# A change to a kernel

A Trainium2 kernel in Tile for eight cores. Each change is traced through the code before it is run; then its result is given, and at the end why.

## The inputs

From the reference program:

~~~python
D_MODEL = 1024
BATCH = 1
SEQ = 256
DEPTH = 2
CTX_LEN = 256
GRID_W = 64
EPS = 1e-6
N_HEADS = 8
HEAD_DIM = 64
V_DIM = 2 * HEAD_DIM
Q_WIDTH = N_HEADS * 2 * HEAD_DIM
K_WIDTH = N_HEADS * 2 * HEAD_DIM
V_WIDTH = N_HEADS * V_DIM
ATTN_WIDTH = V_WIDTH
Q_BLOCK = 128
ROPE_THETA = 10000.0
AXIS_DIM = HEAD_DIM // 2
ROPE_PAIRS = AXIS_DIM // 2
POOL_WINDOWS = (2, 4, 8, 16)
POOL_GROUPS = len(POOL_WINDOWS)
POOL_WIDTH = 512
POOL_GROUP_DIM = POOL_WIDTH // POOL_GROUPS
N_BRANCHES = 2
OFF_POOL = 0
OFF_Q = OFF_POOL + POOL_WIDTH
OFF_K = OFF_Q + Q_WIDTH
OFF_V = OFF_K + K_WIDTH
OFF_G = OFF_V + V_WIDTH
IN_WIDTH = OFF_G + N_BRANCHES * D_MODEL
D_FF = 2752
N_EXPERTS = 8
TOP_K = 2
D_FF_EXPERT = 1408
N_DENSE = (DEPTH + 1) // 2
N_MOE = DEPTH // 2
kernel_name = "hybrid_pool_diffattn_moe_dit"
_drawn_inputs = setup_float32
def setup_float32(seed: int = 0) -> dict:
    key = jax.random.key(0)
    ks = iter(jax.random.split(key, 32))
    def nrm(shape, scale):
        return jax.random.normal(next(ks), shape, jnp.float32) * scale
    D = D_MODEL
    return {
        "x": nrm((BATCH, SEQ, D), 1.0),
        "c": nrm((BATCH, D), 1.0),
        "ctx": nrm((BATCH, CTX_LEN, D), 1.0),
        "c_ctx": nrm((D,), 1.0),
        "w_mod": nrm((DEPTH, D, 6 * D), 0.5 * D ** -0.5),
        "b_mod": nrm((DEPTH, 6 * D), 0.02),
        "norm1_g": 1.0 + nrm((DEPTH, D), 0.02),
        "norm2_g": 1.0 + nrm((DEPTH, D), 0.02),
        "w_in": nrm((DEPTH, D, IN_WIDTH), D ** -0.5),
        "pool_w": nrm((DEPTH, POOL_GROUPS, POOL_GROUP_DIM, POOL_GROUP_DIM), POOL_GROUP_DIM ** -0.5),
        "pool_scale": 1.0 + nrm((DEPTH, POOL_WIDTH), 0.1),
        "lam_q1": nrm((DEPTH, HEAD_DIM), 0.1),
        "lam_k1": nrm((DEPTH, HEAD_DIM), 0.1),
        "lam_q2": nrm((DEPTH, HEAD_DIM), 0.1),
        "lam_k2": nrm((DEPTH, HEAD_DIM), 0.1),
        "subln_g": 1.0 + nrm((DEPTH, V_DIM), 0.02),
        "w_pool_proj": nrm((DEPTH, POOL_WIDTH, D), POOL_WIDTH ** -0.5),
        "w_attn_proj": nrm((DEPTH, ATTN_WIDTH, D), ATTN_WIDTH ** -0.5),
        "w_out": nrm((DEPTH, D, D), D ** -0.5),
        "ffn_w1": nrm((N_DENSE, D, D_FF), D ** -0.5),
        "ffn_w3": nrm((N_DENSE, D, D_FF), D ** -0.5),
        "ffn_w2": nrm((N_DENSE, D_FF, D), D_FF ** -0.5),
        "router_w": nrm((N_MOE, D, N_EXPERTS), D ** -0.5),
        "moe_w1": nrm((N_MOE, N_EXPERTS, D, D_FF_EXPERT), D ** -0.5),
        "moe_w3": nrm((N_MOE, N_EXPERTS, D, D_FF_EXPERT), D ** -0.5),
        "moe_w2": nrm((N_MOE, N_EXPERTS, D_FF_EXPERT, D), D_FF_EXPERT ** -0.5),
        "final_g": 1.0 + nrm((D,), 0.02),
    }
def setup_float32(seed=0):
    import zlib
    import numpy as np
    out = dict(_drawn_inputs(seed))
    spreads = {}
    factors = {'norm1_g': 5.57,
     'norm2_g': 3.097,
     'lam_q1': 5.113,
     'lam_k1': 5.009,
     'lam_q2': 5.644,
     'lam_k2': 5.085,
     'subln_g': 7.727,
     'final_g': 2.796}
    for name, (base, spread) in spreads.items():
        noise = np.random.default_rng([zlib.crc32(name.encode()), seed]).standard_normal(out[name].shape)
        drawn = base * np.exp(spread * noise) if base else spread * noise
        out[name] = __import__('jax').numpy.asarray(drawn.astype(out[name].dtype))
    for name, factor in factors.items():
        out[name] = (out[name] * factor).astype(out[name].dtype)
    return out
def setup_inputs():
    return {k: jnp.asarray(v).astype(jnp.bfloat16) for k, v in setup_float32(0).items()}
~~~

## The kernel

This version passes the check below. Parts that the changes do not touch are left out, as marked.

~~~python
import math
import ml_dtypes
import numpy as np
import concourse.bass as bass
import concourse.tile as tile
from concourse import mybir
AF = mybir.ActivationFunctionType
ALU = mybir.AluOpType
AX = mybir.AxisListType
BF = mybir.dt.bfloat16
F32 = mybir.dt.float32
HF = mybir.dt.float16
FR = mybir.dt.float32r
EPS = 1e-6
ALL = ("core_a", "core_b", "hbm")
GROUPS = [list(range(8))]
def input_shard_spec():
    col3 = (None, None, ALL)
    return {
        "w_mod": (None, ALL, None),
        "c": (None, ALL),
        "c_ctx": (ALL,),
# ... lines 23 to 32 left out
def _tables():
# ... lines 34 to 46 left out
    for p in range(128):
        ax, half, pair = (p // 32) % 2, (p // 16) % 2, p % 16
        ang = pos[ax] * inv[pair]
        c[p] = np.cos(ang)
        s[p] = np.sin(ang) * (1.0 if half == 0 else -1.0)
    t["ropec"], t["ropes"] = c, s
    oh = np.zeros((8, 128, 8), np.float32)
# ... lines 54 to 56 left out
    bp = np.zeros((4, 256, 256), np.float32)
    for g, w in enumerate((2, 4, 8, 16)):
        for q in range(256):
            lo, hi = max(0, q - w // 2), min(256, q + w // 2)
            bp[g, lo:hi, q] = 1.0 / (hi - lo)
            bp[g, q, q] -= 1.0
# ... lines 63 to 66 left out
class _Plan:
    XLAT = 2.6
    def __init__(self, issue):
        self.eng = {"pe": 0.0, "dve": 0.0, "act": 0.0, "pool": 0.0}
        self.cur, self.cure = 0.0, ""
        self.tasks, self.ev = [], {}
        self.banks, self.xs = [], []
        self.groups, self.chunks, self.done_ev = [], [], None
        self.dma_free, self.hold, self.last, self.lastt = 0.0, 0.0, None, 0.0
        self.issue = issue
    def op(self, e, c, inst):
        st = max(self.eng[e], self.cur + (0.12 if self.cure != e else 0.0))
        self.eng[e] = st + c
        self.cur, self.cure = st + c, e
        self.last, self.lastt = inst, max(self.lastt, st)
        while self.feed():
            pass
    def exchange(self, us):
        self.hold = max(self.hold, self.cur + 1.0)
        self.dma_free = max(self.dma_free, self.cur + 0.8) + us
        self.cur, self.cure = max(self.cur + 1.1 + us, self.dma_free + 0.6), ""
    def quiet(self, us):
        self.hold = max(self.hold, self.cur + us)
    def fork(self, t):
        self.save = (self.cur, self.cure)
        self.cur, self.cure = t, "pe"
    def join(self):
        r = self.cur
        self.cur, self.cure = self.save
        return r
    def add(self, gen, prio, name=None, after=()):
        self.tasks.append({"g": gen, "p": prio, "t": self.cur, "n": name, "w": tuple(after) or None, "e": ""})
    def free(self, *ps):
        self.banks += [(self.cur, p) for p in ps]
    def freex(self, x):
        self.xs.append((self.cur, x))
    def ready(self, k):
        w = k["w"]
        if w is None:
            return k["t"]
        if isinstance(w, int):
            return max(k["t"], self.banks[w - 1][0]) if len(self.banks) >= w else None
        if w == "x4":
            return max(k["t"], self.xs[0][0]) if self.xs else None
        w = (w,) if isinstance(w, str) else w
        if any(n not in self.ev for n in w):
            return None
        return max([k["t"]] + [self.ev[n] for n in w])
    def feed(self, force=False):
        if not self.chunks:
            for i, (name, conds, fn) in enumerate(self.groups):
                if all(c in self.ev for c in conds):
                    self.groups.pop(i)
                    self.chunks, self.done_ev = list(fn()), name
                    break
        if not self.chunks:
            return False
        if not force and self.lastt < max(self.dma_free - 0.9, self.hold):
            return False
        us = 0.0
        for dst, s in self.chunks.pop(0):
            self.issue(dst, s, self.last)
            n = 2.0
            for v in s.shape:
                n *= v
            us += n / 330e3 * (2 if s.shape[-1] < 256 else 1)
        self.dma_free = max(self.dma_free, self.lastt + 0.1) + us
        if not self.chunks:
            self.ev[self.done_ev] = self.dma_free + 1.8
        return True
    def fill(self, until):
        n = min(7, int(0.5 * (until - self.eng["pe"]) / 0.27))
        for _ in range(n if n >= 2 else 0):
            self.cur, self.cure = self.eng["pe"], "pe"
            self.warm()
    def run(self):
        while self.tasks:
            best = None
            for k in self.tasks:
                r = self.ready(k)
                if r is None:
                    continue
                key = max(r, self.eng["pe"] - 0.4) + 0.4 * k["p"]
                if best is None or key < best[0]:
                    best = (key, r, k)
            if best is None:
                if not self.feed(True):
                    raise RuntimeError("plan stuck: " + str([(k["n"], k["w"]) for k in self.tasks]))
                continue
            _, r, k = best
            self.fill(r)
            w, val = k["w"], None
            if isinstance(w, int):
                val = [self.banks.pop(0)[1] for _ in range(w)]
            elif w == "x4":
# ... lines 162 to 166 left out
            except StopIteration:
                self.tasks.remove(k)
                if k["n"]:
                    self.ev[k["n"]] = self.cur
class _Eng:
    def __init__(self, plan, eng, name):
        self._p, self._e, self._n = plan, eng, name
    def __getattr__(self, nm):
        f = getattr(self._e, nm)
        def g(*a, **k):
            r = f(*a, **k)
            size = 1
            for key in ("out", "in_", "in0", "rhs"):
                if key in k:
# ... lines 181 to 183 left out
                    size = max(size, n)
            if self._n == "pe":
                ap = k["rhs"]
                n = 1
# ... lines 188 to 196 left out
            elif self._n == "act":
                c = 0.06 + size * 0.00085 + (0.09 if "accum_out" in k else 0)
            else:
                half = nm in ("tensor_scalar", "tensor_copy") and all(k[q].dtype in (BF, HF) for q in ("out", "in0", "in_") if q in k)
                c = 0.06 + size * (0.0005 if half else 0.00105)
            self._p.op(self._n, c, r)
            return r
        return g
def kernel(tc, ins, outs):
# ... lines 206 to 209 left out
    with ExitStack() as st:
        W = st.enter_context(tc.sbuf_pool(name="wts", bufs=1))
        A = st.enter_context(tc.sbuf_pool(name="act", bufs=2))
        PS = st.enter_context(tc.psum_pool(name="ps", bufs=1))
        def load(dst, src, after=None, eng=None):
            d = (eng or nc.sync).dma_start(out=dst, in_=src)
            if after is not None:
                tc.add_manual_dep(d.ins, after.ins.name, mybir.DependencyInfo(mybir.DependencyClass.Sync, mybir.DependencyReason.DATA), reason="load order")
            return d
        P = _Plan(load)
        TE, DV, AC, GP = (_Eng(P, e, n) for e, n in ((nc.tensor, "pe"), (nc.vector, "dve"), (nc.scalar, "act"), (nc.gpsimd, "pool")))
        P.banks = [(0.0, PS.tile([128, 512], F32, name=f"bank{i}")) for i in range(7)]
        wbank = PS.tile([128, 512], F32, name="wbank")
        P.xs = [(0.0, W.tile([128, 8, 256], HF, name=f"xbuf{i}")) for i in range(6)]
        big = [W.tile([128, 8, 256], HF, name=f"big{i}") for i in range(2)]
        cnt = [0]
        def uid(b):
            cnt[0] += 1
            return f"{b}{cnt[0]}"
        def ps1():
            return P.banks.pop(0)[1]
        wtile = lambda shape, dt, name: W.tile(shape, dt, name=uid(name))
        identf = W.tile([128, 128], F32, name="identf")
        load(identf[:], tabs["identf"][:, :])
        rowa = W.tile([2, 128], BF, name="rowa")
        load(rowa[0:1, :], ins["c_ctx"].rearrange("(o p) -> o p", o=1), eng=nc.scalar)
        load(rowa[1:2, :], ins["c"][:, :], eng=nc.scalar)
        wmod = [W.tile([128, 6144], BF, name="wmod0", tag="wmod"), None]
        load(wmod[0][:, 0:2048], ins["w_mod"][0][:, 0:2048])
        early = W.tile([128, 11, 1024], BF, name="early", tag="m2")
        for s, nm in enumerate(("ctx", "x")):
            load(early[:, 2 * s : 2 * s + 2, :], ins[nm][0].rearrange("(t p) d -> p t d", p=128))
        rows = W.tile([34, 128], BF, name="rows")
        load(rows[0:16, :], ins["norm1_g"].rearrange("l (k p) -> (l k) p", p=128), eng=nc.gpsimd)
        load(rows[16:32, :], ins["norm2_g"].rearrange("l (k p) -> (l k) p", p=128), eng=nc.gpsimd)
        load(rows[32:34, :], ins["subln_g"][:, :], eng=nc.gpsimd)
        rowb = W.tile([96, 128], BF, name="rowb")
        load(rowb[:], ins["b_mod"].rearrange("l (k p) -> (l k) p", p=128), eng=nc.gpsimd)
        pid = nc.sync.partition_id()
        pid2 = nc.sync.snap(pid // 2)
        COLS = {"q": (0, 512, 128), "k": (128, 1536, 128), "v": (256, 2560, 128), "u": (384, 0, 64), "gp": (448, 3584, 128), "ga": (576, 4608, 128)}
        win = [W.tile([128, 8, 704], BF, name=f"win{l}", tag=f"win{l}") for l in range(2)]
        def win_chunks(l, nms, split=2):
            o_ = []
            for nm in nms:
                o, c, w = COLS[nm]
                n = 8 // split
                for i in range(split):
                    o_.append([(win[l][:, i * n : i * n + n, o : o + w], ins["w_in"][l][i * n * 128 : (i + 1) * n * 128, bass.ds(pid * w + c, w)].rearrange("(k p) c -> p k c", p=128))])
            return o_
        ident = W.tile([128, 128], BF, name="ident")
        identh = W.tile([128, 128], HF, name="identh")
        identr = W.tile([128, 128], FR, name="identr")
        perm = W.tile([128, 128], BF, name="perm")
        permr = W.tile([128, 128], FR, name="permr")
        ropec = W.tile([128, 256], F32, name="ropec")
        ropes = W.tile([128, 256], F32, name="ropes")
        bpool = W.tile([128, 2, 256], BF, name="bpool")
        onehot = W.tile([128, 8], F32, name="onehot")
        xown_t = W.tile([128, 4, 128], BF, name="xown_t")
        lamr = W.tile([1, 4, 2, 64], BF, name="lamr")
        for ch in win_chunks(0, "k", 2):
            load(*ch[0])
        onesf = W.tile([128, 128], F32, name="onesf")
        DV.memset(onesf[:], 1.0)
        wsrc = W.tile([128, 512], BF, name="wsrc")
        DV.memset(wsrc[:], 0.0)
        mhalf = W.tile([128, 4], F32, name="mhalf")
        DV.memset(mhalf[:], -0.5)
        warm = W.tile([1, 1], F32, name="warm")
        AC.activation(out=warm[:], in_=mhalf[0:1, 0:1], func=AF.Exp)
        P.warm = lambda: TE.matmul(wbank[:], lhsT=wsrc[:, 0:128], rhs=wsrc[:], start=True, stop=True)
        P.cur, P.cure, P.dma_free = 3.4, "", 7.6
        P.fill(3.4)
        DV.tensor_copy(out=ident[:], in_=identf[:])
        DV.tensor_copy(out=identh[:], in_=identf[:])
        for nm_, t_ in (("xC", 6.4), ("xL", 8.0), ("wm", 5.0), ("k0", 9.6)):
            P.ev["S" + nm_] = t_
        col = lambda nm, l: ins[nm][l].rearrange("(k p) c -> p k c", p=128)
        wap, wout, wpp, poolw, psc = [0, 0], [0, 0], [0, 0], [0, 0], [0, 0]
        def proj_loads(l, part):
            if part == 0:
                poolw[l] = W.tile([128, 4, 128], BF, name=f"poolw{l}", tag="poolw")
                wpp[l] = W.tile([128, 4, 128], BF, name=f"wpp{l}", tag="wpp")
                psc[l] = W.tile([4, 128], BF, name=f"psc{l}")
                return [
                    [(poolw[l][:], ins["pool_w"][l].rearrange("g c d -> c g d")), (psc[l][:], ins["pool_scale"][l].rearrange("(g p) -> g p", p=128))],
                    [(wpp[l][:], col("w_pool_proj", l))],
                ]
            lst, nm = ((wap, "w_attn_proj"), (wout, "w_out"))[part - 1]
            t = W.tile([128, 8, 128], BF, name=f"{nm}{l}", tag=nm)
            lst[l] = t
            return [[(t[:, i * 4 : i * 4 + 4], col(nm, l)[:, i * 4 : i * 4 + 4])] for i in range(2)]
        w13 = W.tile([128, 2, 8, 344], BF, name="w13", tag="w13")
        w2 = W.tile([128, 3, 1024], BF, name="w2")
        blk = W.tile([128, 128], F32, name="blk")
        rw = W.tile([128, 8], BF, name="rw")
        fg = W.tile([128, 256], BF, name="fg")
        def misc0():
            o_ = [[(xown_t[:, 2 * s : 2 * s + 2, :], ins[nm][0][:, bass.ds(pid * 128, 128)].rearrange("(t p) c -> p t c", p=128)) for s, nm in enumerate(("ctx", "x"))]]
            o_[0] += [(lamr[:, i], ins[nm][:, :].unsqueeze(0)) for i, nm in enumerate(("lam_q1", "lam_k1", "lam_q2", "lam_k2"))]
            return o_
        def ffn_loads():
            o_ = []
            for i, nm in enumerate(("ffn_w1", "ffn_w3")):
                src = ins[nm][0].rearrange("(k p) c -> p k c", p=128)
                o_ += [[(w13[:, i, 2 * h : 2 * h + 2], src[:, 2 * h : 2 * h + 2])] for h in range(4)]
            o_ += [[(w2[:, k, :], ins["ffn_w2"][0, k * 128 : k * 128 + 128, :])] for k in range(2)]
            o_.append([(w2[0:88, 2, :], ins["ffn_w2"][0, 256:344, :])])
            return o_
        def wmod_loads(l, c0, c1):
            if l == 1:
                wmod[1] = W.tile([128, 6144], BF, name="wmod1", tag="wmod")
            return [[(wmod[l][:, c : c + 1024], ins["w_mod"][l][:, c : c + 1024])] for c in range(c0, c1, 1024)]
        def misc1():
            return [[(rw[:], ins["router_w"][0][bass.ds(pid * 128, 128), :]), (blk[:], tabs["blk"][:, :])]
                    + [(fg[k4 * 32 : k4 * 32 + 32], ins["final_g"].rearrange("(k c) -> k c", k=4)[k4 : k4 + 1, :].to_broadcast([32, 256])) for k4 in range(4)]]
        MW = (768, 640)
        m1, m3, m2 = [0, 0], [0, 0], [0]
        def moe_up(which, h):
            lst, nm, tags = ((m1, "moe_w1", ("wmod", "win1")), (m3, "moe_w3", ("win0", "w13")))[which]
            t = W.tile([128, 8, MW[h]], BF, name=uid("mw"), tag=tags[h])
            lst[h] = t
            src = ins[nm][0, 0].rearrange("(k p) c -> p k c", p=128)[:, :, h * 768 : h * 768 + MW[h]]
            return [[(t[:, kk : kk + 1, :], src[:, kk : kk + 1, :])] for kk in range(8)]
        def moe_down():
            t = W.tile([128, 11, 1024], BF, name="m2", tag="m2")
            m2[0] = t
            src = ins["moe_w2"][0, 0].rearrange("(k p) c -> p k c", p=128)
            return [[(t[:, a : a + 1, :], src[:, a : a + 1, :])] for a in range(0, 11)]
        def early_loads():
            o_ = win_chunks(0, "q", 2)
            o_.append([(perm[:], tabs["perm"][:, :]), (ropec[:], tabs["ropec"][:, :]), (ropes[:], tabs["ropes"][:, :])])
            o_ += win_chunks(0, "vu", 2)
            o_.append([(onehot[:], tabs["onehot"][bass.ds(pid, 1)].rearrange("o p c -> (o p) c")), (bpool[:], tabs["bpool"][bass.ds(pid2, 1)].rearrange("o (t p) c -> p (o t) c", p=128))])
            return o_
        P.groups = [
            ("Learly", (), early_loads),
            ("Lg0", (), lambda: win_chunks(0, ("gp", "ga"))),
            ("Lmisc0", (), misc0),
            ("Lpool0", (), lambda: proj_loads(0, 0)),
            ("Lwap0", (), lambda: proj_loads(0, 1)),
            ("Lmod0", (), lambda: wmod_loads(0, 2048, 6144)),
            ("Lwout0", (), lambda: proj_loads(0, 2)),
# ... lines 354 to 368 left out
        def rsqrt(dst, src, mul, w):
            t = A.tile([128, 4], F32, name="rsq", tag="rsq", bufs=6)
            DV.tensor_scalar(out=t[:, 0:w], in0=src, scalar1=mul, scalar2=EPS, op0=ALU.mult, op1=ALU.add)
            GP.tensor_tensor(out=dst, in0=t[:, 0:w], in1=mhalf[:, 0:w], op=ALU.pow)
        def exch(dst, src, stream, us, **kw):
            with tc.collective(replica_groups=GROUPS, shared_outs=[dst], sems=1, stream=stream) as cc:
                (recv,) = cc.sems
                inc = cc.remote_dma_broadcast_einops(dst, src, remote_sem=recv, **kw)
                cc.wait_inc(recv, inc, acquire=[dst])
            P.exchange(us)
        def gather(dst, src, stream, us=1.46):
            exch(dst, src, stream, us, repeat="R p f -> S p R f")
        def a2a(dst, src, stream, us=1.46):
            exch(dst, src, stream, us, rearrange="R p S f -> S p R f")
        def mm8(p, w, c0, cw, h):
            for k in range(8):
                TE.matmul(p, lhsT=w[:, k, c0 : c0 + cw], rhs=h[:, k, :], start=(k == 0), stop=(k == 7))
        pc = ps1()
        TE.matmul(pc[:, 0:2], lhsT=rowa[:], rhs=ident[0:2, 0:2], start=True, stop=True)
        ccol = wtile([128, 2], F32, "ccol")
        DV.tensor_copy(out=ccol[:], in_=pc[:, 0:2])
# ... lines 390 to 395 left out
        sc = W.tile([128, 4], BF, name="sc")
        DV.tensor_copy(out=sc[:, 0:2], in_=sl[:])
        DV.tensor_tensor(out=sc[:, 2:4], in0=sl[:], in1=sc[:, 0:2], op=ALU.subtract)
        modt = [W.tile([128, 48, 2], F32, name=f"modt{l}") for l in range(2)]
        bcol = W.tile([128, 96], F32, name="bcol")
        cols = W.tile([128, 34], F32, name="cols")
        def mod(l, c0, c1):
            n = c1 - c0
            ms = W.tile([128, n, 2], F32, name=f"modsum{l}{c0}")
            mine = W.tile([128, n, 4], F32, name=f"modmine{l}{c0}")
            for a in range(0, n, 16):
                (p,) = yield 1
                for j in range(a, a + 16):
                    c = c0 + j
                    TE.matmul(p[:, 4 * (j - a) : 4 * (j - a) + 4], lhsT=wmod[l][:, c * 128 : c * 128 + 128], rhs=sc[:], start=True, stop=True)
                yield
                DV.tensor_copy(out=mine[:, a : a + 16], in_=p[:, 0:64].rearrange("p (j s) -> p j s", s=4))
                P.free(p)
                DV.tensor_tensor(out=ms[:, a : a + 16], in0=mine[:, a : a + 16, 0:2], in1=mine[:, a : a + 16, 2:4], op=ALU.add)
            P.ev[f"ms{c0}"] = P.cur
            x = yield "x4"
            al = x[:].rearrange("p r f -> p (r f)").bitcast(F32)[:, 0 : 16 * n].rearrange("p (r f) -> p r f", r=8)
            gather(al, ms[:].rearrange("p j s -> p (j s)"), f"mod{l}", 0.4)
            yield
            DV.reduce_sum(out=modt[l][:, c0:c1], in_=al.rearrange("p r (j s) -> p j s r", s=2), axis=AX.X)
            P.freex(x)
            bm = bcol[:, 48 * l + c0 : 48 * l + c1]
            DV.tensor_tensor(out=modt[l][:, c0:c1], in0=modt[l][:, c0:c1], in1=bm.unsqueeze(2).to_broadcast([128, n, 2]), op=ALU.add)
        def modpart(l, part, s):
            return modt[l][:, part * 8 : part * 8 + 8, s]
        xt = lambda i: early[:, i, :]
        rdg = [[None, None] for _ in range(4)]
        gs1 = [W.tile([128, 8], F32, name=f"gs1{s}") for s in range(2)]
        ss = W.tile([128, 4], F32, name="ss0")
        rs0 = W.tile([128, 4], F32, name="rs0")
        def stats0(s):
            for i in (2 * s, 2 * s + 1):
                junk = early[:, 8 + i % 2, :]
                if i % 2 == 0:
                    AC.activation(out=junk, in_=xt(i), func=AF.Square, accum_out=ss[:, i : i + 1])
                else:
                    DV.scalar_tensor_tensor(out=junk, in0=xt(i), scalar=1.0, in1=xt(i), op0=ALU.mult, op1=ALU.mult, accum_out=ss[:, i : i + 1])
            yield
            rsqrt(rs0[:, 2 * s : 2 * s + 2], ss[:, 2 * s : 2 * s + 2], 1.0 / 1024, 2)
            yield
            for i in (2 * s, 2 * s + 1):
                d32 = A.tile([128, 128], F32, name="d32", tag="dgx")
                DV.tensor_scalar(out=d32[:], in0=identf[:], scalar1=rs0[:, i : i + 1], scalar2=None, op0=ALU.mult)
                hi = W.tile([128, 128], HF, name=f"rdh{i}")
                DV.tensor_copy(out=hi[:], in_=d32[:])
                lo = W.tile([128, 128], HF, name=f"rdl{i}")
                DV.tensor_tensor(out=lo[:], in0=d32[:], in1=hi[:], op=ALU.subtract)
                rdg[i] = [hi, lo]
        def small_cols():
            (p,) = yield 1
            TE.matmul(p[:, 0:34], lhsT=rows[:], rhs=ident[0:34, 0:34], start=True, stop=True)
            TE.matmul(p[:, 64:160], lhsT=rowb[:], rhs=ident[0:96, 0:96], start=True, stop=True)
            yield
            DV.tensor_copy(out=cols[:], in_=p[:, 0:34])
            DV.tensor_copy(out=bcol[:], in_=p[:, 64:160])
            P.free(p)
        def gs1_task():
            for s in range(2):
                DV.scalar_tensor_tensor(out=gs1[s][:], in0=modpart(0, 1, s), scalar=1.0, in1=cols[:, 0:8], op0=ALU.add, op1=ALU.mult)
            yield
        hT = big
        def htask(s):
            def evac(k2, p, t):
                for kk in range(2):
                    k = 2 * k2 + kk
                    sh = modpart(0, 0, s)[:, k : k + 1]
                    P.fork(t)
                    if kk == 0:
                        AC.activation(out=hT[s][:, k, :], in_=p[:, 0:256], func=AF.Identity, scale=gs1[s][:, k : k + 1], bias=sh)
                    else:
                        DV.tensor_scalar(out=hT[s][:, k, :], in0=p[:, 256:512], scalar1=gs1[s][:, k : k + 1], scalar2=sh, op0=ALU.mult, op1=ALU.add)
                    r = P.join()
                P.free(p)
                return r
            todo = []
            for k2 in range(4):
                (p,) = yield 1
                for kk in range(2):
                    k = 2 * k2 + kk
                    for i in range(2):
                        for h in range(2):
                            c = kk * 256 + i * 128
                            TE.matmul(p[:, c : c + 128], lhsT=xt(2 * s + i)[:, k * 128 : k * 128 + 128], rhs=rdg[2 * s + i][h][:], start=(h == 0), stop=(h == 1))
                todo.append((k2, p, P.cur))
                if k2 == 1:
                    yield ("gs1",)
                if k2 >= 1:
                    evac(*todo.pop(0))
            yield
            P.cur = evac(*todo.pop(0))
        nlam = W.tile([128, 2], F32, name="nlam")
        subc = W.tile([128, 2], F32, name="subc")
        lam0 = [0.8 - 0.6 * math.exp(-0.3 * l) for l in range(2)]
        def lam_task():
            lp = A.tile([1, 2, 2, 64], F32, name="lp", bufs=1)
            lv = lamr[:].rearrange("o (a b) l d -> o a b l d", b=2)
            DV.tensor_tensor(out=lp[:], in0=lv[:, :, 0], in1=lv[:, :, 1], op=ALU.mult)
            ls = wtile([1, 2, 2], F32, "ls")
# ... lines 499 to 506 left out
            (p,) = yield 1
            TE.matmul(p[:, 0:2], lhsT=onesf[0:1, :], rhs=nl[:], start=True, stop=True)
            yield
            DV.tensor_copy(out=nlam[:], in_=p[:, 0:2])
            P.free(p)
            for l in range(2):
                DV.tensor_scalar(out=subc[:, l : l + 1], in0=cols[:, 32 + l : 33 + l], scalar1=1.0 - lam0[l], scalar2=None, op0=ALU.mult)
        wc = [0, 0]
        def pool_weights(l):
            (p,) = yield 1
            for g in range(4):
                TE.matmul(p[:, g * 128 : g * 128 + 128], lhsT=poolw[l][:, g, :], rhs=ident[:], start=True, stop=True)
            yield
            pw = A.tile([128, 4, 128], BF, name="pw", tag="pw", bufs=1)
            AC.copy(out=pw[:], in_=p[:].rearrange("p (g c) -> p g c", g=4))
            P.free(p)
            (p,) = yield 1
            TE.matmul(p[:, 0:4], lhsT=psc[l][:], rhs=ident[0:4, 0:4], start=True, stop=True)
            yield
            scol = wtile([128, 4], F32, "scol")
            DV.tensor_copy(out=scol[:], in_=p[:, 0:4])
            P.free(p)
            pwT = A.tile([128, 4, 128], HF, name="pwT", tag="pwT", bufs=1)
            for g in range(4):
                DV.tensor_scalar(out=pwT[:, g, :], in0=pw[:, g, :], scalar1=scol[:, g : g + 1], scalar2=None, op0=ALU.mult)
            wc[l] = W.tile([64, 8, 128], HF, name=f"wc{l}", tag="wc")
            for hh in range(2):
                (p2,) = yield 1
                for r in range(4):
                    rr = hh * 4 + r
                    TE.matmul(p2[0:64, r * 128 : r * 128 + 128], lhsT=pwT[:, rr // 2, (rr % 2) * 64 : (rr % 2) * 64 + 64], rhs=wpp[l][:, rr // 2, :], start=True, stop=True)
                yield
                AC.copy(out=wc[l][:, hh * 4 : hh * 4 + 4, :], in_=p2[0:64, :].rearrange("p (r c) -> p r c", r=4))
                P.free(p2)
        def shf16(l, part):
            t = W.tile([128, 8, 2], HF, name=uid("shf"))
            DV.tensor_copy(out=t[:], in_=modt[l][:, part * 8 : part * 8 + 8, :])
            return t
        def bias_cols(res, sh, tiles, ss_=(0, 1)):
            sh = sh()
            n, w_ = len(tiles), len(ss_)
            t = W.tile([128, n, w_], F32, name=uid("bias"))
            th_ = W.tile([128, n, w_], F32, name=uid("biash"))
            DV.memset(t[:], 0.0)
            for a in range(0, n, 4):
                (p,) = yield 1
                grp = tiles[a : a + 4]
                for j, (w, c0, cw) in enumerate(grp):
                    for k in range(8):
                        TE.matmul(p[0:cw, w_ * j : w_ * j + w_], lhsT=w[:, k, c0 : c0 + cw], rhs=sh[:, k, ss_[0] : ss_[-1] + 1], start=(k == 0), stop=(k == 7))
                yield
                if all(cw == 128 for _, _, cw in grp):
                    DV.tensor_copy(out=t[:, a : a + len(grp)], in_=p[:, 0 : w_ * len(grp)].rearrange("p (j s) -> p j s", s=w_))
                else:
                    for j, (w, c0, cw) in enumerate(grp):
                        DV.tensor_copy(out=t[0:cw, a + j], in_=p[0:cw, w_ * j : w_ * j + w_])
                P.free(p)
            DV.tensor_scalar(out=th_[:], in0=t[:], scalar1=0.5, scalar2=None, op0=ALU.mult)
            res += [t, th_]
        def rope_in(p, ca, sa, scale, tag):
            t1 = A.tile([128, 256], FR, name="rp1", tag="rp1" + tag)
            t2 = A.tile([128, 256], FR, name="rp2", tag="rp2" + tag)
            DV.scalar_tensor_tensor(out=t1[:], in0=p, scalar=scale, in1=ca, op0=ALU.mult, op1=ALU.mult)
            DV.scalar_tensor_tensor(out=t2[:], in0=p, scalar=scale, in1=sa, op0=ALU.mult, op1=ALU.mult)
            return t1, t2
        def ropemm(p2, t1, t2):
            TE.matmul(p2[:, 0:256], lhsT=identr[:], rhs=t1[:], start=True, stop=False)
            TE.matmul(p2[:, 0:256], lhsT=permr[:], rhs=t2[:], start=False, stop=True)
        Z = {}
        def zqk0(key, h, nm, rope, scale):
            (p,) = yield 1
            mm8(p[:, 0:256], win[0], COLS[nm][0], 128, h)
            r = W.tile([128, 256], FR, name=uid(nm), tag=f"{nm}{key[2]}")
# ... lines 580 to 592 left out
        def zv(l, s, h, pool, rs=None, vb=None):
            cw = 192 if pool else 128
            vs, us = [], []
            for tt in range(2):
# ... lines 597 to 600 left out
                v = W.tile([128, 128], HF, name=uid("v"), tag=f"v{s}{tt}")
# ... lines 602 to 606 left out
                if pool:
                    u = W.tile([128, 64], HF, name=uid("u"))
# ... lines 609 to 622 left out
            mt = A.tile([64, 256], HF, name="mt", tag="mt")
# ... lines 624 to 629 left out
        def gates(l, s, h, rb=None, bz=None):
            for i, nm in enumerate(("gp", "ga")):
# ... lines 632 to 634 left out
                t = A.tile([128, 256], HF, name="thg", tag="thg", bufs=2)
                if rb is None:
                    AC.activation(out=t[:], in_=p[:, 0:256], func=AF.Tanh, scale=0.5)
                else:
                    t0 = A.tile([128, 256], F32, name="gt0", tag="gt0")
# ... lines 640 to 642 left out
                g = W.tile([128, 256], HF, name=uid("g"), tag=f"g{s}{i}")
# ... lines 644 to 647 left out
        def att(l, s, qt, qT, ks):
            nk = 2 * len(ks)
            tg = f"{s}{qt}"
            sm = A.tile([128, 2], F32, name="sm", tag="sm" + tg)
# ... lines 652 to 657 left out
            nm = A.tile([128, 2], F32, name="nm", tag="nm" + tg)
            for m in range(2):
                DV.reduce_max(out=nm[:, m : m + 1], in_=pq[m][:, 0 : nk * 128], axis=AX.X, negate=True)
                e = A.tile([128, nk * 128], HF, name="e", tag=f"e{m}{tg}", bufs=1)
# ... lines 662 to 665 left out
            rc = A.tile([128, 2], F32, name="rc", tag="rc" + tg)
            DV.reciprocal(out=rc[:], in_=sm[:])
            rt = A.tile([128, 1], F32, name="rt", tag="rt" + tg)
            DV.scalar_tensor_tensor(out=rt[:], in0=rc[:, 1:2], scalar=sm[:, 0:1], in1=nlam[:, l : l + 1], op0=ALU.mult, op1=ALU.mult)
            dg = A.tile([128, 128], HF, name="dg", tag="dg" + tg, bufs=1)
# ... lines 671 to 676 left out
            aT = A.tile([128, nk * 128], HF, name="aT", tag="aT" + tg, bufs=1)
# ... lines 678 to 689 left out
            j = A.tile([128, 128], F32, name="jo", tag="jo")
            hs = A.tile([128, 1], F32, name="hs", tag="hs" + tg)
            AC.activation(out=j[:], in_=po[:, 0:128], func=AF.Square, scale=rc[:, 0:1], accum_out=hs[:])
            rs = A.tile([128, 1], F32, name="rs", tag="rs" + tg)
            rsqrt(rs[:], hs[:], 1.0 / 128, 1)
            yield
            f = A.tile([128, 1], F32, name="f", tag="f" + tg)
            DV.tensor_tensor(out=f[:], in0=rs[:], in1=rc[:, 0:1], op=ALU.mult)
            on = A.tile([128, 128], HF, name="on", tag="on" + tg, bufs=1)
# ... lines 699 to 705 left out
        PG = {}
        def merge_pool(l, s):
            x = Z["m", l, s]
            (p,) = yield 1
            for r in range(8):
                TE.matmul(p[:, 0:256], lhsT=wc[l][:, r, :], rhs=x[0:64, r, :], start=(r == 0), stop=(r == 7))
            P.freex(x)
            yield
            t1 = W.tile([128, 256], F32, name=uid("pg"), tag=f"pg{s}")
            DV.tensor_tensor(out=t1[:], in0=p[:, 0:256], in1=Gt[l, s, 0][:], op=ALU.mult)
            P.free(p)
            PG[l, s] = t1
# ... lines 718 to 733 left out
        xown = [W.tile([128, 256], F32, name=f"xown{s}", tag=f"xown{s}") for s in range(2)]
        def xown_task():
            for s in range(2):
                (p,) = yield 1
                for t in range(2):
                    TE.matmul(p[:, t * 128 : t * 128 + 128], lhsT=xown_t[:, 2 * s + t, :], rhs=ident[:], start=True, stop=True)
                yield
                DV.tensor_copy(out=xown[s][:], in_=p[:, 0:256])
                P.free(p)
        XM = {}
        def merge(l, s, xo):
# ... lines 745 to 752 left out
            t2 = A.tile([128, 256], F32, name="mt2", tag="mt2")
            DV.tensor_tensor(out=t2[:], in0=p[:, 0:256], in1=Gt[l, s, 1][:], op=ALU.mult)
            P.free(p)
            y = A.tile([128, 256], HF, name="y", tag="y")
# ... lines 757 to 765 left out
            xn_ = W.tile([128, 256], F32, name=uid("xo"))
# ... lines 767 to 769 left out
        SP = {}
        def spread(key, xo, gso, stream, extra=None):
            xb = A.tile([128, 256], HF, name="xb", tag="xb")
# ... lines 773 to 779 left out
            sq = A.tile([128, 256], F32, name="sq", tag="sq")
# ... lines 781 to 791 left out
            sall = W.tile([128, 8, w], F32, name=uid("sall"))
# ... lines 793 to 796 left out
            rs = W.tile([128, 2], F32, name=uid("rsx"))
# ... lines 798 to 800 left out
            for tt in range(2):
                dg = A.tile([128, 128], F32, name="dgx", tag=f"dgs{tt}")
# ... lines 803 to 808 left out
            rb = W.tile([128, 256], F32, name=uid("rb"), tag="rb" + stream)
# ... lines 810 to 812 left out
        def glu(us, key, tiles, bias, ubuf, rbe):
            h = SP[key][0]
            def evac(j, pa, pb, cw, t0):
# ... lines 816 to 818 left out
                u1 = A.tile([128, 256], HF, name="u1r", tag="u1r", bufs=3)
                DV.tensor_tensor(out=u1[0:cw, :], in0=pa[0:cw, 0:256], in1=rb[0:cw, :], op=ALU.mult)
                t = A.tile([128, 256], HF, name="gt", tag="gt", bufs=3)
                AC.activation(out=t[0:cw, :], in_=u1[0:cw, :], func=AF.Tanh, scale=0.5, bias=bh[0][0:cw])
                u3 = A.tile([128, 256], HF, name="u3r", tag="u3r", bufs=3)
                DV.tensor_tensor(out=u3[0:cw, :], in0=pb[0:cw, 0:256], in1=rb[0:cw, :], op=ALU.mult)
                P.free(pa, pb)
                w_ = A.tile([128, 256], HF, name="gw", tag="gw", bufs=3)
                DV.tensor_scalar(out=w_[0:cw, :], in0=t[0:cw, :], scalar1=0.5, scalar2=0.5, op0=ALU.mult, op1=ALU.add)
                g_ = A.tile([128, 256], HF, name="gg", tag="gg", bufs=3)
# ... lines 829 to 833 left out
            todo = []
            for j, (wa, wb, c0, cw, need) in enumerate(tiles):
                yield need
                pa, pb = yield 2
                mm8(pa[0:cw, 0:256], wa(), c0, cw, h)
                mm8(pb[0:cw, 0:256], wb(), c0, cw, h)
                if todo:
                    evac(*todo.pop(0))
# ... lines 842 to 850 left out
        def bcols(bias, j, s):
            t, th_ = bias
            return (t[:, 2 * j, s : s + 1], t[:, 2 * j + 1, s : s + 1]), (th_[:, 2 * j, s : s + 1],)
        def ffn(s):
            us = []
            tl = [(lambda: w13[:, 0], lambda: w13[:, 1], c0, cw, ("Lffn",)) for c0, cw in ((0, 128), (128, 128), (256, 88))]
            yield from glu(us, f"f{s}", tl, lambda j: bcols(bias0, j, s), A.tile([128, 3, 256], HF, name="uf", tag=f"uf{s}", bufs=1), (f"sp0{s}", "bias0"))
            send = big[s]
            todo = []
            def evac(d, p, t0):
                P.fork(t0)
                if d % 2:
                    AC.copy(out=send[:, d, :], in_=p[:, 0:256])
                else:
                    DV.tensor_copy(out=send[:, d, :], in_=p[:, 0:256])
                P.free(p)
                return P.join()
            for d in range(8):
                (p,) = yield 1
                for kk, cw in enumerate((128, 128, 88)):
                    TE.matmul(p[:, 0:256], lhsT=w2[0:cw, kk, d * 128 : d * 128 + 128], rhs=us[kk][0:cw, :], start=(kk == 0), stop=(kk == 2))
                if todo:
                    evac(*todo.pop(0))
                todo.append((d, p, P.cur))
                if d == 5:
                    P.quiet(1.6)
            P.ev[f"ffn{s}"] = P.cur
            yield
            P.cur = evac(*todo.pop(0))
# ... lines 880 to 887 left out
            t = W.tile([128, 256], F32, name=uid("x1"), tag=f"xown{s}")
# ... lines 889 to 891 left out
        vb = W.tile([128, 2, 128], F32, name="vb")
        bqk = []
        def vb_task():
            wl = win[1]
            (p,) = yield 1
            for s in range(2):
                for k in range(8):
                    TE.matmul(p[:, s * 128 : s * 128 + 128], lhsT=shn[0][:, k, s : s + 1].to_broadcast([128, 128]), rhs=wl[:, k, 256:384], start=(k == 0), stop=(k == 7))
            yield
            DV.tensor_copy(out=vb[:], in_=p[:, 0:256].rearrange("p (s c) -> p s c", s=2))
            P.free(p)
        def bqk_task():
            for i, scale in ((0, 0.125), (1, 1.0)):
                t1 = A.tile([128, 256], FR, name="rp1", tag="rp1")
                t2 = A.tile([128, 256], FR, name="rp2", tag="rp2")
# ... lines 907 to 911 left out
                t = W.tile([128, 256], F32, name=uid("bqk"))
# ... lines 913 to 915 left out
        def kC1():
            xx = SP["C1"][0]
            (p,) = yield 1
            mm8(p[:, 0:256], win[1], 128, 128, xx)
            yield ("spC1", "bz")
            t0 = A.tile([128, 256], F32, name="kc0", tag="gt0")
            DV.tensor_tensor(out=t0[:], in0=p[:, 0:256], in1=SP["C1"][1][:], op=ALU.mult)
            P.free(p)
            kC = W.tile([128, 256], FR, name="kC1", tag="k0")
            AC.activation(out=kC[:], in_=t0[:], func=AF.Identity, bias=bz[0][:, 1, 0:1])
            Z["k", 1, 0] = kC
        rc_rs = [W.tile([128, 256], F32, name="rcL"), W.tile([128, 256], F32, name="rsnL")]
        def rcl_task():
            for i, t in enumerate((ropec, ropes)):
                DV.tensor_tensor(out=rc_rs[i][:], in0=t[:], in1=SP["L1"][1][:], op=ALU.mult)
            yield
        def qkL1(i, c0, scale, nm):
            (p,) = yield 1
            mm8(p[:, 0:256], win[1], c0, 128, SP["L1"][0])
            yield ("rcl", "bqk")
            t1, t2 = rope_in(p[:, 0:256], rc_rs[0][:], rc_rs[1][:], scale, "")
# ... lines 937 to 940 left out
            r = W.tile([128, 256], FR, name=uid("qk1"), tag=nm + "1")
            DV.tensor_tensor(out=r[:], in0=p2[:, 0:256], in1=bqk[i][:], op=ALU.add)
            P.free(p2)
            Z[nm, 1, 1] = r
        def zv1(s):
            key = names[s] + "1"
            yield from zv(1, s, SP[key][0], s == 1, SP[key][2], vb[:, s])
        def gates1():
            yield from gates(1, 1, SP["L1"][0], SP["L1"][1], bz[1])
        def perm_task():
            DV.tensor_copy(out=identr[:], in_=identf[:])
            DV.tensor_copy(out=permr[:], in_=perm[:])
            yield
        def seq(*gs):
            for g in gs:
                yield from g
        def after(names_, mk, n=None):
            if names_:
                yield tuple(names_)
            yield from mk()
        def T(name, prio, deps, mk):
            P.add(after(deps, mk), prio, name)
        def shf(lst, l, part):
            def f():
                lst.append(shf16(l, part))
                return lst[0]
            return f
        for l, s in ((0, 0), (0, 1), (1, 1)):
            aown[l, s] = W.tile([128, 256], HF, name=f"aown{l}{s}")
        T("mod0a", 0, ("Swm",), lambda: mod(0, 0, 16))
        T("st0", 0, ("SxC",), lambda: stats0(0))
        T("st1", 0.5, ("SxL",), lambda: stats0(1))
        T("cols", 0, (), small_cols)
        T("gs1", 0, ("mod0a", "cols"), gs1_task)
        T("hC", 1, ("st0",), lambda: htask(0))
        T("hL", 1, ("st1",), lambda: htask(1))
        T("perm", 1, ("gs1", "Learly"), perm_task)
        for s in (0, 1):
            S_ = names[s]
            T(f"k0{s}", 0, ("h" + S_, "Sk0") + (("perm",) if s else ()), lambda s=s: zqk0(("k", 0, s), hT[s], "k", s == 1, 1.0))
        T("q01", 0, ("hL", "perm"), lambda: zqk0(("q", 0, 1), hT[1], "q", True, 0.125))
        T("q00", 1, ("hC", "Learly"), lambda: zqk0(("q", 0, 0), hT[0], "q", False, 0.125))
        T("z0", 0.5, ("hC", "Learly"), lambda: zv(0, 0, hT[0], True))
        T("z1", 0.5, ("hL", "Learly"), lambda: zv(0, 1, hT[1], True))
        T("nlam", 1, ("cols", "Lmisc0", "hC", "hL"), lam_task)
        for s in (1, 0):
            T(f"gates{s}", 2, ("hC", "hL", "Lg0"), lambda s=s: gates(0, s, hT[s]))
        for s in (1, 0):
            ks = [("k", 0, j) for j in range(s + 1)]
            for qt in range(2):
                T(f"at0{s}{qt}", 0 + (1 - s), (f"q0{s}",) + tuple(f"k0{j}" for j in range(s + 1)), lambda s=s, qt=qt, ks=ks: att(0, s, qt, ("q", 0, s), ks))
        T("wc0", 2, ("Lpool0",), lambda: pool_weights(0))
        T("mod0b", 2, ("Lmod0",), lambda: mod(0, 16, 48))
        T("own0", 2, ("mod0b", "cols"), lambda: own_task(0))
        T("xown", 2, ("Lmisc0",), xown_task)
        for s in (1, 0):
            T(f"pg0{s}", 1.5, ("wc0", f"z{s}", f"g0{s}0"), lambda s=s: merge_pool(0, s))
        for s in (1, 0):
            pr = 0 if s else 1
            T(f"mg{s}", pr, (f"at0{s}0", f"at0{s}1"), lambda s=s: merge(0, s, xown[s]))
            T(f"sp0{s}", pr, (f"mg{s}",), lambda s=s: spread(f"f{s}", XM[0, s], own[0][1][:, 1, s : s + 1], names[s]))
            T(f"x1{s}", pr, (f"xf{s}",), lambda s=s: ffn(s))
        T("bias0", 1.5, ("Lffn", "mod0b"), lambda: bias_cols(bias0, shf(sh2, 0, 3), [(w13[:, i], c0, cw) for c0, cw in ((0, 128), (128, 128), (256, 88)) for i in range(2)]))
        T("mod1", 2, ("Lmod1",), lambda: mod(1, 0, 48))
        T("own1", 2, ("mod1", "cols"), lambda: own_task(1))
        T("bz", 2, ("mod1", "Lwin1k", "Lwin1g"), lambda: bias_cols(bz, shf(shn, 1, 0), [(win[1], c, 128) for c in (0, 128, 448, 576)]))
        T("vb", 2, ("bz",), vb_task)
# ... lines 1008 to 1022 left out
        def z1free():
            P.freex(SP["C1"][0])
            P.freex(SP["L1"][0])
            return
            yield
        T("z1all", 0, ("kC1", "zC1", "kL1", "qL1", "zL1", "gates1_", "vb", "bz"), z1free)
        moe_tiles = [(0, i * 128, 128) for i in range(6)] + [(1, i * 128, 128) for i in range(5)]
        def moe_list(h):
            o_ = []
            for q, c0, cw in moe_tiles:
                if q == h:
                    o_ += [(m1[q][:], c0, cw), (m3[q][:], c0, cw)]
            return o_
        def biasm_task(h):
            yield from bias_cols(biasm[h], (shf(sh21, 1, 3) if not sh21 else (lambda: sh21[0])), moe_list(h), (1,))
        T("bm0", 2, ("mod1", "Lm1a", "Lm3a"), lambda: biasm_task(0))
        T("bm1", 2, ("bm0", "Lm1b", "Lm3b"), lambda: biasm_task(1))
        rwx = W.tile([128, 2, 8], F32, name="rwx")
        def rw_task():
            DV.tensor_scalar(out=rwx[:, 0], in0=rw[:], scalar1=own[1][1][:, 1, 1:2], scalar2=None, op0=ALU.mult)
            DV.tensor_scalar(out=rwx[:, 1], in0=rw[:], scalar1=own[1][0][:, 3, 1:2], scalar2=None, op0=ALU.mult)
            yield
        T("rwx", 2, ("own1", "Lmisc1"), rw_task)
        def extra(p):
            x = XM[1, 1]
            for tt in range(2):
                TE.matmul(p[:, 2 + 8 * tt : 10 + 8 * tt], lhsT=x[:, tt * 128 : tt * 128 + 128], rhs=rwx[:, 0], start=True, stop=True)
            TE.matmul(p[:, 18:26], lhsT=onesf[:], rhs=rwx[:, 1], start=True, stop=True)
            return 26
        T("spM", 0, ("mgL1", "rwx"), lambda: spread("M", XM[1, 1], own[1][1][:, 1, 1:2], "L", extra))
        gb = W.tile([128, 256], F32, name="gb")
        def route():
            _, rb, rs, tot = SP["M"]
            dgs = []
            for tt in range(2):
# ... lines 1058 to 1078 left out
                dg = A.tile([128, 128], F32, name="dgx", tag=f"dgs{tt}")
# ... lines 1080 to 1083 left out
            for tt in range(2):
                TE.matmul(pg[:, tt * 128 : tt * 128 + 128], lhsT=onesf[:], rhs=dgs[tt][:], start=True, stop=True)
            yield
            AC.copy(out=gb[:], in_=pg[:, 0:256])
            P.free(pg)
        T("gb", 2, ("spM",), route)
        def moe():
            us = []
            def bias(j):
                h, jj = (0, j) if j < 6 else (1, j - 6)
                return bcols(biasm[h], jj, 0)
            tl = [(lambda q=q: m1[q], lambda q=q: m3[q], c0, cw, (("Lm1a", "Lm3a"), ("Lm1b", "Lm3b", "bm1"))[q]) for q, c0, cw in moe_tiles]
            yield from glu(us, "M", tl, bias, W.tile([128, 11, 256], HF, name="um", tag="w2"), ("spM", "bm0"))
            yield ("gb", "Lm2")
# ... lines 1098 to 1101 left out
            def evac(d, p, t0):
                g, k4 = d % 2, d // 2
                t = A.tile([128, 256], F32, name="ft", tag="mt2")
                DV.scalar_tensor_tensor(out=t[:], in0=p[:, 0:256], scalar=m5[:, d : d + 1], in1=gb[:], op0=ALU.mult, op1=ALU.mult)
                P.free(p)
                sv = big[g][:, 0:4].rearrange("p a f -> p (a f)").rearrange("p (s k t) -> p s k t", s=8, k=4)
                DV.scalar_tensor_tensor(out=sv[:, :, k4, :], in0=v8(XM[1, 1][:]), scalar=onehot[:, d : d + 1], in1=v8(t[:]), op0=ALU.mult, op1=ALU.add)
            rc_ = []
            def xch(g):
                x = P.xs.pop(0)[1]
                xv = x[:, 0:4].rearrange("p a f -> p (a f)").rearrange("p (r f) -> p r f", r=8)
                sv = big[g][:, 0:4].rearrange("p a f -> p (a f)").rearrange("p (s f) -> p s f", s=8)
                a2a(xv, sv, names[g], 0.73)
                rc_.append(xv)
# ... lines 1116 to 1129 left out
            for g in range(2):
# ... lines 1131 to 1134 left out
                j = A.tile([128, 128], F32, name="jf", tag="jf")
# ... lines 1136 to 1141 left out
            of = W.tile([128, 256], BF, name="of")
# ... lines 1143 to 1152 left out
~~~

## The check

Each version is built for the chip and then run in the instruction-level simulator with its race detector on. The run must end, and the outputs must be finite and agree with the reference within bounds. A version can fail by a data race, a semaphore race, a deadlock, NaN or inf, wrong values, a read of memory that it has not written, or a refusal by the build. The simulator fills memory that was never written with NaN and refuses most reads of bytes that still belong to an earlier tile. Tile gives a tile its slot at its first write; tiles of one tag take their slots in the order in which the code first writes them, while other ready work may be reordered; a deadlock over slots is found when the kernel is built.

## Change 1, to the kernel above

~~~diff
--- before.py
+++ after.py
@@ -74,12 +74,17 @@
         self.groups, self.chunks, self.done_ev = [], [], None
         self.dma_free, self.hold, self.last, self.lastt = 0.0, 0.0, None, 0.0
         self.issue = issue
+        self.early = False
+        self.chain, self.prev, self.order = True, {}, None
     def op(self, e, c, inst):
         st = max(self.eng[e], self.cur + (0.12 if self.cure != e else 0.0))
         self.eng[e] = st + c
         self.cur, self.cure = st + c, e
+        if self.chain and e in self.prev:
+            self.order(inst, self.prev[e])
+        self.prev[e] = inst
         self.last, self.lastt = inst, max(self.lastt, st)
-        while self.feed():
+        while self.early and self.feed():
             pass
     def exchange(self, us):
         self.hold = max(self.hold, self.cur + 1.0)
@@ -134,8 +139,13 @@
         if not self.chunks:
             self.ev[self.done_ev] = self.dma_free + 1.8
         return True
+    def urgent(self, name):
+        while name not in self.ev:
+            self.feed(True)
+        self.early = True
     def fill(self, until):
-        n = min(7, int(0.5 * (until - self.eng["pe"]) / 0.27))
+        gap = until - self.eng["pe"]
+        n = min(7, int(0.4 * gap / 0.27)) if gap > 1.5 else 0
         for _ in range(n if n >= 2 else 0):
             self.cur, self.cure = self.eng["pe"], "pe"
             self.warm()
@@ -217,6 +227,7 @@
                 tc.add_manual_dep(d.ins, after.ins.name, mybir.DependencyInfo(mybir.DependencyClass.Sync, mybir.DependencyReason.DATA), reason="load order")
             return d
         P = _Plan(load)
+        P.order = lambda a, b: tc.add_manual_dep(a.ins, b.ins.name, mybir.DependencyInfo(mybir.DependencyClass.NoSync, mybir.DependencyReason.DATA), reason="plan order")
         TE, DV, AC, GP = (_Eng(P, e, n) for e, n in ((nc.tensor, "pe"), (nc.vector, "dve"), (nc.scalar, "act"), (nc.gpsimd, "pool")))
         P.banks = [(0.0, PS.tile([128, 512], F32, name=f"bank{i}")) for i in range(7)]
         wbank = PS.tile([128, 512], F32, name="wbank")
@@ -283,7 +294,7 @@
         P.fill(3.4)
         DV.tensor_copy(out=ident[:], in_=identf[:])
         DV.tensor_copy(out=identh[:], in_=identf[:])
-        for nm_, t_ in (("xC", 6.4), ("xL", 8.0), ("wm", 5.0), ("k0", 9.6)):
+        for nm_, t_ in (("xC", 6.4), ("xL", 8.0), ("wm", 5.0), ("rows", 8.6), ("k0", 9.6)):
             P.ev["S" + nm_] = t_
         col = lambda nm, l: ins[nm][l].rearrange("(k p) c -> p k c", p=128)
         wap, wout, wpp, poolw, psc = [0, 0], [0, 0], [0, 0], [0, 0], [0, 0]
@@ -307,7 +318,6 @@
         fg = W.tile([128, 256], BF, name="fg")
         def misc0():
             o_ = [[(xown_t[:, 2 * s : 2 * s + 2, :], ins[nm][0][:, bass.ds(pid * 128, 128)].rearrange("(t p) c -> p t c", p=128)) for s, nm in enumerate(("ctx", "x"))]]
-            o_[0] += [(lamr[:, i], ins[nm][:, :].unsqueeze(0)) for i, nm in enumerate(("lam_q1", "lam_k1", "lam_q2", "lam_k2"))]
             return o_
         def ffn_loads():
             o_ = []
@@ -341,6 +351,7 @@
             o_ = win_chunks(0, "q", 2)
             o_.append([(perm[:], tabs["perm"][:, :]), (ropec[:], tabs["ropec"][:, :]), (ropes[:], tabs["ropes"][:, :])])
             o_ += win_chunks(0, "vu", 2)
+            o_[2] += [(lamr[:, i], ins[nm][:, :].unsqueeze(0)) for i, nm in enumerate(("lam_q1", "lam_k1", "lam_q2", "lam_k2"))]
             o_.append([(onehot[:], tabs["onehot"][bass.ds(pid, 1)].rearrange("o p c -> (o p) c")), (bpool[:], tabs["bpool"][bass.ds(pid2, 1)].rearrange("o (t p) c -> p (o t) c", p=128))])
             return o_
         P.groups = [
@@ -412,11 +423,12 @@
                 DV.tensor_copy(out=mine[:, a : a + 16], in_=p[:, 0:64].rearrange("p (j s) -> p j s", s=4))
                 P.free(p)
                 DV.tensor_tensor(out=ms[:, a : a + 16], in0=mine[:, a : a + 16, 0:2], in1=mine[:, a : a + 16, 2:4], op=ALU.add)
-            P.ev[f"ms{c0}"] = P.cur
             x = yield "x4"
             al = x[:].rearrange("p r f -> p (r f)").bitcast(F32)[:, 0 : 16 * n].rearrange("p (r f) -> p r f", r=8)
             gather(al, ms[:].rearrange("p j s -> p (j s)"), f"mod{l}", 0.4)
-            yield
+            if c0 + l == 0:
+                P.urgent("Learly")
+            yield ("cols",)
             DV.reduce_sum(out=modt[l][:, c0:c1], in_=al.rearrange("p r (j s) -> p j s r", s=2), axis=AX.X)
             P.freex(x)
             bm = bcol[:, 48 * l + c0 : 48 * l + c1]
@@ -970,7 +982,7 @@
         T("mod0a", 0, ("Swm",), lambda: mod(0, 0, 16))
         T("st0", 0, ("SxC",), lambda: stats0(0))
         T("st1", 0.5, ("SxL",), lambda: stats0(1))
-        T("cols", 0, (), small_cols)
+        T("cols", 0, ("Srows",), small_cols)
         T("gs1", 0, ("mod0a", "cols"), gs1_task)
         T("hC", 1, ("st0",), lambda: htask(0))
         T("hL", 1, ("st1",), lambda: htask(1))
~~~

### Trace

1. The hunks in order.
   - `_Plan.__init__` adds `early`, `chain`, `prev` and `order`.
   - `op` adds an edge from each instruction to the previous one on its engine, and gates `feed` on `early`.
   - New `urgent` forces feeds until a named event exists.
   - `fill` gives fewer warm matmuls (`wbank`, `wsrc`).
   - `P.order` is bound to a NoSync manual dependency.
   - A new event `Srows` is set at 8.6.
   - The four `lamr` loads leave `misc0` for `early_loads`, into `o_[2]`.
   - `mod` drops `P.ev["ms..."]`, calls `P.urgent("Learly")` for the first gather, and yields on `cols`.
   - Task `cols` now depends on `Srows`.
   - No new tile, pool tag, PSUM bank or semaphore is declared, so no space sum is needed.

2. Is `order` callable at the first `op`? `P.order = lambda a, b: ...` stands directly after `P = _Plan(load)`. The first traced op is `DV.memset(onesf[:], 1.0)`, much later. On it `"dve" not in prev`, so only `prev["dve"]` is set. The second, `DV.memset(wsrc...)`, calls `order(second, first)`, that is `add_manual_dep(second.ins, first.ins.name, NoSync)`. The existing `load` passes the later instruction first and the earlier name second, so the direction agrees: later depends on earlier. The returned objects already served as `after.ins.name` through `self.last`. This closes.

3. Can the chain close a cycle by itself? Every new edge runs from an instruction to one traced before it on the same engine. Data edges and the load edges (`after` is the last traced op) also run backwards in trace order, so these edges alone cannot form a loop. A NoSync edge removes no data wait: a tile's read-after-write edges remain. So an ordering edge can neither create a race nor let a reader pass a writer.

4. Can the chain turn a slot wait into a deadlock? It can if a tag's next tile is first written, in trace order, before a later access of the tile it must displace, and that later access stands behind the blocked write on a chained engine.
   - `d32`, tag `dgx`: each trip of `stats0` writes it, reads it into `hi` and `lo`, and moves on. None of the four trips (i=0,1,2,3) has a yield inside.
   - `rsq`, bufs 6: written and read inside `rsqrt`.
   - `u1r`, `gt`, `u3r`, `gw`: written in one printed `evac` body with no yield there; lines 829 to 833 are left out.
   - `rp1`/`rp2` with empty suffix: `bqk_task` ends before `qkL1` passes `yield ("rcl", "bqk")`, leaving kL1 and qL1, two tiles for bufs 2.
   - `k0`: `kC1` writes it after `spC1`, long after the `at0` tasks in the printed dependency names.
   - `pw` and `pwT`: written once per `pool_weights` call, read in that call.
   - PSUM banks, `xbuf` and `big` are fixed tiles handed on by Python lists; a reuse is an ordinary backward write-after-read edge.
   
   Tags `wc`, `wmod` and `m2` are refilled under conditions in left-out lines, so their order is not shown here. No printed case gives a forward wait.

5. Does `urgent` end? In `mod(0, 0, 16)`, `c0 + l == 0` holds; for `mod(0,16,48)` the sum is 16 and for `mod(1,0,48)` it is 1, so the call happens once. `Learly` is first in `P.groups` with conditions `()`. `feed(True)` pops it, and `chunks` has 2 (q) + 1 (perm) + 4 (v, u) + 1 (onehot, bpool) = 8 entries. Call 1 issues chunk 0; call 8 empties the list and sets `ev["Learly"]`, and the loop stops. If an earlier stall in `run` had forced some chunks, only the rest remain. If all had been issued, the event exists already. It closes, and `early` is then True.

6. Can gating `feed` starve the plan before that? Tasks that start on the clock, `mod0a` (`Swm`), `st0`, `st1` and `cols`, need no group. If nothing is ready, `run` still calls `self.feed(True)`. `mod0a` uses `wmod[0][:, 0:2048]`, columns 0 to 15 times 128 = 2048, loaded by hand at the top, so no missing load is read.

7. Does `yield ("cols",)` wait for itself? `cols` needs `Srows`, set in the loop before any task, and one bank. It does not need `mod0a`. Before `gs1` exists, `hC` and `hL` stop at `("gs1",)` holding two banks each, four of at most seven; one was taken by `pc`, whose release lies in left-out lines, so at least two others remain. `mod0a` has freed its own bank. `cols` can take one, then `mod0a` resumes and `gs1` follows. No loop of events.

8. Who writes `bcol` before `mod` reads `bm`? `small_cols` writes `bcol` and `cols`. Delaying it to 8.6 could have put its trace after `mod0a`'s add, a read of bytes never written. The tuple yield resumes only when `"cols"` is in `ev`, set after the generator ends. So the writer is always traced first, and the data edge follows.

9. Who writes `lamr` before `lam_task`? `o_[2]` after two q chunks is the list `[(perm), (ropec), (ropes)]`: indices 0 and 1 are q, and v and u sit at 3 to 6. The `+=` extends that list with the same four destination and source pairs as before. `nlam` still waits on `Lmisc0`, a later group than `Lg0` and `Learly`. `feed` takes the first group whose conditions hold, and both `Learly` and `Lg0` have none, so `Learly` is fully issued before `Lmisc0`. The loads precede the read.

10. What loses its event with `ms{c0}`? No printed task or group waits on `ms0` or `ms16`. The groups on lines 354 to 368 are left out. A consumer there would end in `plan stuck`, but no printed line names one. This is noted as the open point.

11. `fill`: `P.fill(3.4)` gives gap 3.4 and `int(0.4*3.4/0.27)` = 5 warm matmuls into `wbank`, with `start=True`, from the zeroed `wsrc`. No printed line reads `wbank`. Values do not depend on the count.

12. Weighing: all new edges point backwards, each moved load is traced before its reader, and the riskiest access, `bm` from `bcol`, is held by `yield ("cols",)`. The residual doubts are an unseen consumer of `ms16` and slot order on refilled tags under the chain. The forecast is a pass.

Verdict before the run: it passes the check (chance of passing: 75 in 100).

### Result

The version passed the check.

## Why change 1 passed

A near version read memory that it had not written, or went out of bounds:

~~~text
concourse.bass_interp.WorkerFailure: Worker process crashed during simulation: 1 (exit code 1)
Worker 1 raised RuntimeError: Attempt to read data for sbuf tensor bcol_185 (id: 48) accessed memory that's uninitialized
~~~

From that version to this one:

~~~diff
--- before.py
+++ after.py
@@ -76,8 +76,12 @@
         self.issue = issue
         self.early = False
+        self.chain, self.prev, self.order = True, {}, None
     def op(self, e, c, inst):
         st = max(self.eng[e], self.cur + (0.12 if self.cure != e else 0.0))
         self.eng[e] = st + c
         self.cur, self.cure = st + c, e
+        if self.chain and e in self.prev:
+            self.order(inst, self.prev[e])
+        self.prev[e] = inst
         self.last, self.lastt = inst, max(self.lastt, st)
         while self.early and self.feed():
@@ -224,4 +228,5 @@
             return d
         P = _Plan(load)
+        P.order = lambda a, b: tc.add_manual_dep(a.ins, b.ins.name, mybir.DependencyInfo(mybir.DependencyClass.NoSync, mybir.DependencyReason.DATA), reason="plan order")
         TE, DV, AC, GP = (_Eng(P, e, n) for e, n in ((nc.tensor, "pe"), (nc.vector, "dve"), (nc.scalar, "act"), (nc.gpsimd, "pool")))
         P.banks = [(0.0, PS.tile([128, 512], F32, name=f"bank{i}")) for i in range(7)]
@@ -424,5 +429,5 @@
             if c0 + l == 0:
                 P.urgent("Learly")
-            yield
+            yield ("cols",)
             DV.reduce_sum(out=modt[l][:, c0:c1], in_=al.rearrange("p r (j s) -> p j s r", s=2), axis=AX.X)
             P.freex(x)
~~~

The place that could most easily have broken is the bias add in `mod`, which reads `bm = bcol[:, 48 * l + c0 : 48 * l + c1]`. The only printed writer of `bcol` is `DV.tensor_copy(out=bcol[:], in_=p[:, 64:160])` in `small_cols`. The change makes that task wait for `Srows` at 8.6, so its place in the trace is no longer sure to come before the add.

Tile derives dependencies in trace order. A read traced before its writer gets no read-after-write edge and finds bytes that nothing has written.

The near version has a bare `yield` there. Its run stopped with "Attempt to read data for sbuf tensor bcol_185 (id: 48) accessed memory that's uninitialized", which is that read. In this version `yield ("cols",)` resumes `mod` only when `"cols"` is in `P.ev`, and `run` sets that event after `small_cols` has ended, so the writer is always traced first.

The difference also adds the `order` chain. Its NoSync edges follow trace order, so they could not put a late writer ahead of an early reader; the yield is the deciding line. Each line was not run alone. The rule comes from the code and the message.

In the passing kernel `T("cols", 0, (), small_cols)` had no clock dependency and was ready from the start, which likely kept it first.

On a chip. No chip run of this version is shown, and a pass in the simulator leaves that open.

The trace in hindsight. The forecast was right. Step 8 decided it: it named `bcol`, its writer `small_cols`, the delay to 8.6 and the closing `yield ("cols",)`, and the near version's message shows that fault. Recounted: 8 chunks in `early_loads` (2 q, 1 tables, 4 for v and u, 1 last), 5 warm matmuls from `int(0.4*3.4/0.27)`, and one call of `urgent`.

Step 4 rested partly on left-out lines for the tags `wc`, `wmod` and `m2`, and step 10 on the left-out groups. The pass settles both, since either would have stopped the build: there is no slot deadlock under the chain, and no `plan stuck` from a lost `ms` event.

To carry over. When a change delays a task in a generator-driven planner, list every buffer that task writes and check that each reader waits on the task's event, because Tile gives no edge to a reader traced before its writer.
